# A change to a kernel

A Trainium2 kernel in raw Bass. Each change is traced through the code before it is run; then its result is given, and at the end why.

## The inputs

From the reference program:

~~~python
D_MODEL = 1024
BATCH = 1
SEQ = 512
DEPTH = 2
DEC_BATCH = 8
DEC_SEQ = 16
PAST_LEN = 128
CHUNK = 64
GROUP_W = D_MODEL // 4
HEAD_DIM = 64
N_HEADS_G = GROUP_W // HEAD_DIM
POOL_WINDOWS = (2, 4, 8, 16)
POOL_GW = GROUP_W // len(POOL_WINDOWS)
POOL_STATE = max(POOL_WINDOWS) - 1
CONV_W = 3
RWKV_DECAY_RANK = 32
RWKV_A_RANK = 32
RWKV_GATE_RANK = 64
RWKV_IN = 3 * GROUP_W + RWKV_DECAY_RANK + RWKV_A_RANK + RWKV_GATE_RANK
RWKV_SPLITS = (GROUP_W, 2 * GROUP_W, 3 * GROUP_W, 3 * GROUP_W + RWKV_DECAY_RANK,
               3 * GROUP_W + RWKV_DECAY_RANK + RWKV_A_RANK)
POOL_IN = GROUP_W
CONV_IN = 3 * GROUP_W
SB_IN = 3 * GROUP_W
PROJ_IN = POOL_IN + RWKV_IN + CONV_IN + SB_IN
PROJ_SPLITS = (POOL_IN, POOL_IN + RWKV_IN, POOL_IN + RWKV_IN + CONV_IN)
D_FF = 256 * ((8 * D_MODEL // 3 + 255) // 256)
Q_BLOCK = 128
RMS_EPS = 1e-6
GN_EPS = 64e-5
kernel_name = 'hybrid_stream_encoder_step'
_drawn_inputs = setup_inputs
def setup_inputs(seed: int = 0) -> dict:
    key = jax.random.key(seed)
    kk = jax.random.split(key, 32)
    L, D, G, H, N = DEPTH, D_MODEL, GROUP_W, N_HEADS_G, HEAD_DIM
    def nrm(i, shape, s):
        return jax.random.normal(kk[i], shape, jnp.float32) * s
    return {
        'x_prompt': nrm(0, (BATCH, SEQ, D), 1.0),
        'x_sample': nrm(1, (DEC_BATCH, DEC_SEQ, D), 1.0),
        'cache_sb_k': nrm(2, (L, DEC_BATCH, PAST_LEN, H, N), 1.0),
        'cache_sb_v': nrm(3, (L, DEC_BATCH, PAST_LEN, H, N), 1.0),
        'state_wkv': nrm(4, (L, DEC_BATCH, H, N, N), 0.5),
        'state_shift': nrm(5, (L, DEC_BATCH, RWKV_IN), 1.0),
        'state_conv': nrm(6, (L, DEC_BATCH, CONV_W - 1, G), 1.0),
        'state_pool': nrm(7, (L, DEC_BATCH, POOL_STATE, G), 1.0),
        'norm_g': 1.0 + nrm(8, (L, 6, D), 0.05),
        'ffn_w_gate': nrm(9, (L, 2, D, D_FF), D ** -0.5),
        'ffn_w_up': nrm(10, (L, 2, D, D_FF), D ** -0.5),
        'ffn_w_down': nrm(11, (L, 2, D_FF, D), D_FF ** -0.5),
        'w_in': nrm(12, (L, D, PROJ_IN), D ** -0.5),
        'w_out': nrm(13, (L, D, D), D ** -0.5),
        'pool_w': nrm(14, (L, len(POOL_WINDOWS), POOL_GW, POOL_GW), POOL_GW ** -0.5),
        'pool_scale': 1.0 + nrm(15, (L, G), 0.1),
        'rwkv_mu': jax.random.uniform(kk[16], (L, RWKV_IN), jnp.float32),
        'rwkv_w0': jax.random.uniform(kk[17], (L, G), jnp.float32, -6.0, -1.0),
        'rwkv_w2': nrm(18, (L, RWKV_DECAY_RANK, G), 0.1),
        'rwkv_a0': nrm(19, (L, G), 0.1),
        'rwkv_a2': nrm(20, (L, RWKV_A_RANK, G), 0.1),
        'rwkv_g2': nrm(21, (L, RWKV_GATE_RANK, G), RWKV_GATE_RANK ** -0.5),
        'rwkv_k_k': 1.0 + nrm(22, (L, G), 0.1),
        'rwkv_k_a': 1.0 + nrm(23, (L, G), 0.1),
        'rwkv_r_k': nrm(24, (L, H, N), 0.1),
        'rwkv_ln_w': 1.0 + nrm(25, (L, G), 0.05),
        'rwkv_ln_b': nrm(26, (L, G), 0.02),
        'conv_w': nrm(27, (L, CONV_W, G), CONV_W ** -0.5),
    }
def setup_inputs(seed=0):
    import zlib
    import numpy as np
    out = dict(_drawn_inputs(seed))
    spreads = {}
    factors = {'rwkv_ln_w': 3.159, 'rwkv_ln_b': 7.579}
    for name, (base, spread) in spreads.items():
        noise = np.random.default_rng([zlib.crc32(name.encode()), seed]).standard_normal(out[name].shape)
        drawn = base * np.exp(spread * noise) if base else spread * noise
        out[name] = __import__('jax').numpy.asarray(drawn.astype(out[name].dtype))
    for name, factor in factors.items():
        out[name] = (out[name] * factor).astype(out[name].dtype)
    return out
~~~

## The kernel

This version passes the check below. Parts that the changes do not touch are left out, as marked.

~~~python
import math
from contextlib import ExitStack
import concourse.bass as bass
from concourse import mybir
from concourse.alu_op_type import AluOpType as ALU
F32 = mybir.dt.float32
F32R = mybir.dt.float32r
ACT = mybir.ActivationFunctionType
P = 128
DEPTH, D, TP, NSTR, TS, PAST = 2, 1024, 512, 8, 16, 128
T = TP + NSTR * TS
TT = T // P
PT = TP // P
HALF = T // 2
DC = D // P
G = D // 4
GC = G // P
NH, HD = 4, 64
FF = 2816
FT = FF // P
RANKS = (32, 32, 64)
RWKV_IN = 3 * G + sum(RANKS)
RC = RWKV_IN // P
POOL_ST, CONV_W = 15, 3
PROJ = G + RWKV_IN + 6 * G
SLOTS = 8
CH = 64
NCH = P // CH
DECAY = math.exp(-0.5)
EPS, GN_EPS = 1e-6, 64e-5
W_RWKV = [8, 4, 5, 2, 3, 6, 7]
W_SB = [15, 16, 17, 18, 19, 20]
W_CONV = [9, 10, 11, 12, 13, 14]
W_POOL = [0, 1]
W_TILES = W_RWKV + W_CONV + W_POOL + W_SB
NW = len(W_TILES)
STATES_AT, DECAY_AT, A_AT, GATE_AT, KK_AT, BONUS_AT, TAILS_AT = 1, 3, 5, 7, 9, 11, 17
DOWN_CUTS = [(0, 8), (8, 15), (15, 22)]
FFN_BLOCKS = FT + len(DOWN_CUTS) * DC // 2
MIX_BLOCKS = [(NW + 1) // 2 + DC // 2, NW // 2 + DC // 2]
LAYER_BLOCKS = [2 * FFN_BLOCKS + m for m in MIX_BLOCKS]
VEC = {}
# ... lines 43 to 45 left out
NV = sum(c for _, c in VEC.values())
CON = {}
# ... lines 48 to 52 left out
NCON = sum(c for _, c in CON.values())
KEPT = CON["reset"][0]
def constants(np):
    t = np.zeros((P, NCON), np.float32)
    def put(name, a):
        at, n = CON[name]
        t[:, at:at + n] = a.reshape(P, n)
# ... lines 60 to 66 left out
    put("reset", np.tile(np.where(tok < TP, tok % CH != 0, (tok - TP) % TS != 0) * 1.0, (P, 1)))
# ... lines 68 to 77 left out
SAMPLE_LEVELS, PROMPT_LEVELS = 3, 5
UNITS = (PT + 1) * NH
def levels_before(l, tt):
    return l * (PT * PROMPT_LEVELS + SAMPLE_LEVELS) + tt * PROMPT_LEVELS
def inner_levels_before(l, tt):
    return l * (PT * (PROMPT_LEVELS - 1) + SAMPLE_LEVELS - 1) + tt * (PROMPT_LEVELS - 1)
def build(nc, io):
    es = ExitStack()
    with es:
        sems = {}
        def sem(name):
            if name not in sems:
                sems[name] = es.enter_context(nc.semaphore(name))
            return sems[name]
        def sb(name, shape, dt=F32, stack=es):
            return stack.enter_context(nc.sbuf_tensor(name, shape, dt))
        XT = sb("xT", [P, DC, T])
        RAW = [sb(f"w_raw{s}", [P, SLOTS, P]) for s in (0, 1)]
        WSP = [sb(f"w_split{s}", [P, 2, SLOTS, P], F32R) for s in (0, 1)]
        SCR = sb("scratch", [P, 2, T])
        ACC = sb("square_sums", [P, T])
        CONS = sb("consts", [P, KEPT])
        VROW = sb("vec_rows", [NV, P])
        LV = sb("layer_vecs", [P, NV])
        KA1 = sb("one_minus_k_a", [P, GC])
        COLS = sb("token_cols", [P, TT])
        EPSC = sb("eps_cols", [P, 3])
        SMALLW = sb("rank_weights", [P, G])
        scope = ExitStack()
        H = sb("h_split", [P, DC, 2, T], F32R, scope)
        scope.close()
        scope = ExitStack()
        Y = sb("y", [P, DC, T], stack=scope)
# ... lines 111 to 113 left out
        HID = sb("hidden_split", [P, FT, 2, T], F32R, scope)
        scope.close()
        scope = ExitStack()
        IO = sb("token_rows", [P, TT, D], stack=scope)
        scope.close()
        scope = ExitStack()
        YM = sb("y_mixer", [P, DC, T], stack=scope)
        scope.close()
        mix = ExitStack()
        XS = sb("xs", [P, RC, T], stack=mix)
        SBQ = sb("sb_qkv", [P, 6, T], stack=mix)
        CS = sb("decay_sum", [P, GC, T], stack=mix)
        CSP = sb("decay_sum_before", [P, GC, T], stack=mix)
        BA = sb("kk_a", [P, GC, T], stack=mix)
        KK = sb("kk", [P, GC, T], stack=mix)
        GA = sb("gate", [P, GC, T], stack=mix)
        BV = sb("bonus_v", [P, GC, T], stack=mix)
        scope = ExitStack()
        RWP = sb("rw_prompt", [P, RC, 1 + TP], stack=scope)
        RWS = sb("rw_sample", [P, RC, NSTR, 1 + TS], stack=scope)
        PBP = sb("pool_prompt", [P, GC, POOL_ST + TP], stack=scope)
        PBS = sb("pool_sample", [P, GC, NSTR, POOL_ST + TS], stack=scope)
        CV = sb("conv_in", [P, 6, T], stack=scope)
        ZP = sb("z_prompt", [P, GC, 2 + TP], stack=scope)
        ZS = sb("z_sample", [P, GC, NSTR, 2 + TS], stack=scope)
        RESET = sb("reset", [P, T], stack=scope)
        ICNT = sb("inv_counts", [P, GC, 16], stack=scope)
        IW = sb("inv_windows", [P, GC], stack=scope)
        scope.close()
        scope = ExitStack()
        VT = sb("v_rows", [P, TT, G], stack=scope)
        VC = sb("v_cache", [P, NSTR, G], stack=scope)
        KC = sb("k_cache", [P, NSTR, G], stack=scope)
        KCT = sb("k_cacheT", [P, GC, NSTR, PAST], stack=scope)
        QM = sb("q_masked", [P, GC, NSTR * (P + TS)], stack=scope)
        KE = sb("keep", [P, 2, TP + 8], stack=scope)
        AT = sb("attnT", [P, 2, 4, P], stack=scope)
        scope.close()
        scope = ExitStack()
        LTG = sb("beta_scores", [P, NH, 2, P], stack=scope)
        KTG = sb("kappa_scores", [P, NH, 2, P], stack=scope)
        X = sb("inv", [P, NH, P], stack=scope)
        XTR = sb("invT", [P, NH, P], stack=scope)
        NT = sb("level_blocks", [P, 2, NH, P], stack=scope)
        T1 = sb("level_product", [P, NH, P], stack=scope)
        AR = sb("alpha_rho_by_head", [P, 2, GC, 2, P], stack=scope)
        AFS = sb("alpha", [P, 2, GC, P], stack=scope)
        RFS = sb("rho", [P, 2, GC, P], stack=scope)
        PCS = sb("chunk_decay", [P, 2, GC, NSTR], stack=scope)
        BK = sb("beta_kappa", [P, 2, GC, P], stack=scope)
        TOK = sb("beta_kappa_v_rows", [P, 3, G], stack=scope)
        MVS = sb("mv", [P, G], stack=scope)
        RH = sb("rhs", [P, G], stack=scope)
        NU = sb("minus_u", [P, G], stack=scope)
        ST = sb("state_prompt", [P, GC, P], stack=scope)
        STS = sb("state_sample", [P, NSTR, GC, P], stack=scope)
        TRI = sb("triangles", [P, 2, P], stack=scope)
        LEV1 = sb("level1_mask", [P, P], stack=scope)
        LEV = sb("level_masks", [P, 6, P], stack=scope)
        ROWM = sb("row_masks", [P, NSTR], stack=scope)
        scope.close()
        mix.close()
        IDENT = CONS[:, CON["ident"][0]:CON["ident"][0] + P]
        ONES = CONS[:, CON["ones"][0]:CON["ones"][0] + P]
        HEADS = CONS[:, CON["headones"][0]:CON["headones"][0] + P]
        SEE = [CONS[:, CON[n][0]:CON[n][0] + P] for n in ("see_prompt", "see_sample")]
        PS = es.enter_context(nc.psum_tensor("ps", [P, 8, 512], F32))
        PSF = PS[:].rearrange("p b n -> p (b n)")
        def pset(q):
            return PS[:, 2 * q:2 * q + 2, 0:HALF]
        def halves(ap):
            return ap.rearrange("p (a n) -> p a n", a=2)
        def vec(name, c):
            return LV[:, VEC[name][0] + c:VEC[name][0] + c + 1]
        SGB, HB = SCR[:, 0, :], SCR[:, 1, :]
        SQR = [SCR[:, 0, :], ACC[:, :]]
        STIN = BV[:].rearrange("p g t -> p (g t)")[:, 0:RWKV_IN]
        STIN2 = KK[:].rearrange("p g t -> p (g t)")
        PW = ACC[:, 0:2 * P].rearrange("p (g n) -> p g n", g=2)
        CVF = CV[:].rearrange("p s t -> p (s t)")
        TAIL = SCR[:].rearrange("p s t -> p (s t)")
        OUTS = RWP[:].rearrange("p c t -> p (c t)")
        KT = SCR[:].rearrange("p s t -> p (s t)").rearrange("p (i n) -> p i n", i=TT)
        KCF = KC[:].rearrange("p b n -> p (b n)")
        SIG = KCF[:, 0:2 * TP].rearrange("p (s n) -> p s n", s=2)
        AW = KCF[:, 2 * TP:4 * TP].rearrange("p (s n) -> p s n", s=2)
        EXPS = SCR[:].rearrange("p s t -> p (s t)")[:, 0:3 * G].rearrange("p (k g n) -> p k g n", k=3, g=GC)
        BP = SCR[:].rearrange("p s t -> p (s t)")[:, 3 * G:5 * G].rearrange("p (k g n) -> p k g n", k=2, g=GC)
        SBF = SBQ[:].rearrange("p s t -> p (s t)")
        SN = SBF[:, 0:NSTR * G].rearrange("p (b g n) -> p b g n", b=NSTR, g=GC)
        NM = SBF[:, NSTR * G:NSTR * G + 2 * 512].rearrange("p (k b n) -> p k b n", k=2, b=NSTR)
        block = es.enter_context(nc.Block())
        def base(l, s, seg):
            return l * LAYER_BLOCKS[s] + (0, FFN_BLOCKS, FFN_BLOCKS + MIX_BLOCKS[s])[seg]
# ... lines 208 to 213 left out
            def load_block(s, k, src, n=SLOTS):
                sp.wait_ge(sem(f"hi_ready{s}"), k + 1)
                sp.wait_ge(sem(f"lo_ready{s}"), k + 1)
                sp.sem_inc(sem("slot_seen"), 1)
                sp.dma_start(RAW[s][:, 0:n, :], src).then_inc(sem(f"raw_loaded{s}"), 16)
            def load_ffn(l, f):
                k0, k1 = base(l, 0, 2 * f), base(l, 1, 2 * f)
                with sp.Fori(0, FT) as j:
                    load_block(0, k0 + j, w_gu_v[0][l, f, :, :, bass.ds(j * P, P)])
                    load_block(1, k1 + j, w_gu_v[1][l, f, :, :, bass.ds(j * P, P)])
                with sp.Fori(0, DC // 2) as i:
                    for m in (0, 1):
                        for b, (r0, r1) in enumerate(DOWN_CUTS):
                            q = m * 3 + b
                            load_block(q % 2, base(l, q % 2, 2 * f) + FT + i * 3 + q // 2,
                                       w_dn_v[l, f, :, r0:r1, bass.ds((i * 2 + m) * P, P)], r1 - r0)
# ... lines 230 to 234 left out
                sp.wait_ge(sem("vec_ready"), l + 1)
# ... lines 236 to 253 left out
                        sp.wait_ge(sem("y_added"), 1 + (l * 3 + 1) * DC)
# ... lines 255 to 321 left out
            def low(s, k):
                pool.wait_ge(sem(f"hi_ready{s}"), k + 2)
                nc.gpsimd.tensor_tensor(WSP[s][:, 1], RAW[s][:], WSP[s][:, 0].bitcast(F32), ALU.subtract).then_inc(sem(f"lo_ready{s}"), 1)
# ... lines 325 to 352 left out
        def _(act):
            A = nc.scalar.activation
            def round_weights(s, k):
                act.wait_ge(sem(f"raw_loaded{s}"), 16 * (k + 1))
                act.wait_ge(sem(f"block_used{s}"), k)
                A(WSP[s][:, 0], RAW[s][:], ACT.Copy).then_inc(sem(f"hi_ready{s}"), 1)
            def after_block(s, k):
                act.wait_ge(sem(f"block_used{s}"), k + 1)
                round_weights(s, k + 1)
            def prenorm(p):
                for c in range(DC):
                    act.wait_ge(sem("x_ready"), p * DC + c + 1)
                    if c >= 2:
                        act.wait_ge(sem("squares_summed"), p * DC + c - 1)
                    A(SQR[c % 2], XT[:, c, :], ACT.Square).then_inc(sem("squares"), 1)
                act.wait_ge(sem("squares_summed"), (p + 1) * DC)
                A(COLS[:], PS[:, 7, 0:TT], ACT.Sqrt, bias=EPSC[:, 0:1], scale=1.0 / D).then_inc(sem("pre_root"), 1)
                for c in range(DC):
                    act.wait_ge(sem("h_full"), p * DC + c + 1)
                    A(H[:, c, 0, :], SCR[:, c % 2, :], ACT.Copy).then_inc(sem("h_hi"), 1)
            def y_tiles(p, blocks, Y=Y):
                with act.Fori(0, DC // 2) as i:
                    for m in (0, 1):
                        blk = blocks(i, m)
                        for s, k in blk[:-1]:
                            after_block(s, k)
                        s, k = blk[-1]
                        after_block(s, k)
                        act.wait_ge(sem("y_copied"), 3 + p * DC + i * 2 + m)
                        act.wait_ge(sem("y_added"), 1 + p * DC + i * 2 + m)
                        A(SGB, Y[:, i * 2 + m, :], ACT.Square).then_inc(sem("y_squares"), 1)
            def postnorm(p, half):
                act.wait_ge(sem("post_summed"), p + 1)
                four = 4.0 if half else 1.0
                A(COLS[:], PS[:, 7, 0:TT], ACT.Sqrt, bias=EPSC[:, 1:2] if half else EPSC[:, 0:1], scale=four / D).then_inc(sem("post_root"), 1)
            def ffn(l, f):
                n = l * 2 + f
                with act.Fori(0, FT // 2) as i:
                    for jj in (0, 1):
                        j = i * 2 + jj
                        k0, k1 = base(l, 0, 2 * f) + j, base(l, 1, 2 * f) + j
                        act.wait_ge(sem("block_used0"), k0 + 1)
                        act.wait_ge(sem("hidden"), 2 + n * FT + j)
                        A(halves(SGB), pset(2 * jj), ACT.Silu).then_inc(sem("silu"), 1)
                        round_weights(0, k0 + 1)
                        after_block(1, k1)
                        act.wait_ge(sem("hidden"), 3 + n * FT + j)
                        A(HID[:, j, 0, :], HB, ACT.Copy).then_inc(sem("hidden_hi"), 1)
                y_tiles(l * 3 + 2 * f, lambda i, m: [((m * 3 + b) % 2, base(l, (m * 3 + b) % 2, 2 * f) + FT + i * 3 + (m * 3 + b) // 2) for b in range(3)])
                postnorm(l * 3 + 2 * f, True)
            act.wait_ge(sem("zeroed"), 1)
            nc.scalar.copy(EPSC[:, 2:3], EPSC[:, 0:1]).then_inc(sem("silu"), 1)
            act.drain()
            nc.scalar.copy(EPSC[:, 2:3], EPSC[:, 0:1]).then_inc(sem("y_squares"), 1)
            act.drain()
            nc.scalar.copy(EPSC[:, 2:3], EPSC[:, 0:1]).then_inc(sem("u_out"), 1)
            for name in ("silu", "u_out", "hi_ready0", "hi_ready1"):
                act.sem_inc(sem(name), 1)
            round_weights(0, 0)
            round_weights(1, 0)
            with act.Fori(0, DEPTH) as l:
                prenorm(l * 3)
                ffn(l, 0)
                prenorm(l * 3 + 1)
                for t, w in enumerate(W_TILES):
                    k = base(l, t % 2, 1) + t // 2
                    act.wait_ge(sem(f"block_used{t % 2}"), k + 1)
                    src = pset(t % 2)
                    if w in W_RWKV or w in W_POOL:
# ... lines 422 to 424 left out
                        A(dp[:, c, pre + HALF:pre + TP], src[:, 1, 0:TP - HALF], ACT.Copy)
                        A(ds[:, c, :, pre:], src[:, 1, TP - HALF:HALF].rearrange("p (b t) -> p b t", b=NSTR), ACT.Copy).then_inc(sem("u_out"), 1)
                    else:
                        dst = SBQ[:, w - W_SB[0], :] if w in W_SB else CV[:, w - W_CONV[0], :]
                        A(halves(dst), src, ACT.Copy).then_inc(sem("u_out"), 1)
                    round_weights(t % 2, k + 1)
                    if t == DECAY_AT - 1:
                        act.wait_ge(sem("ranks_shifted"), l + 1)
                        A(XS[0:32, 6, :], XS[0:32, 6, :], ACT.Tanh)
                        A(XS[64:128, 6, :], XS[64:128, 6, :], ACT.Sigmoid)
                        act.drain().then_inc(sem("gates_ready"), 1)
                    if t == DECAY_AT:
                        act.wait_ge(sem("decay_in"), l + 1)
                        for o in range(GC):
                            A(halves(CS[:, o, :]), pset(2 + o), ACT.Sigmoid, bias=vec("w0", o))
                        act.drain().then_inc(sem("decay_ready"), 1)
                    if t == A_AT:
                        act.wait_ge(sem("a_in"), l + 1)
# ... lines 443 to 467 left out
                def attnT_out(u):
                    act.wait_ge(sem("attn_turned"), l * UNITS + u + 1)
                    if u >= 2:
                        act.wait_ge(sem("attn_done"), l * UNITS + u - 1)
                    nb = (u // NH + 1) if u < PT * NH else 2
                    A(AT[:, u % 2, 0:nb, :], PS[:, 2 + u % 2, 0:nb * P].rearrange("p (b n) -> p b n", b=nb), ACT.Copy).then_inc(sem("attnT_out"), 1)
# ... lines 474 to 489 left out
                def exps(tt):
                    ts = slice(tt * P, (tt + 1) * P)
                    A(EXPS[:, 0], CS[:, :, ts], ACT.Exp, scale=-DECAY)
                    A(EXPS[:, 1], CS[:, :, ts], ACT.Exp, scale=DECAY)
                    A(EXPS[:, 2], CSP[:, :, ts], ACT.Exp, scale=-DECAY)
                    act.drain().then_inc(sem("exps_ready"), 1)
                exps(0)
                for tt in range(TT):
# ... lines 498 to 506 left out
                    for v in range(SAMPLE_LEVELS if sample else PROMPT_LEVELS):
                        for a in (0, 1):
                            act.wait_ge(sem(f"t1_in{a}"), levels_before(l, tt) + v + 1)
                            A(T1[:, 2 * a:2 * a + 2, :], PS[:, 4 + 2 * a, 0:256].rearrange("p (h n) -> p h n", h=2), ACT.Copy).then_inc(sem(f"t1_out{a}"), 1)
                    if not sample:
                        for c in range(NCH):
                            act.wait_ge(sem("u_in"), l * (PT * NCH + 1) + tt * NCH + c + 1)
                            A(NU[64 * c:64 * c + 64, :], PS[64 * c:64 * c + 64, 1, 0:G], ACT.Copy, scale=-1.0).then_inc(sem("u_done"), 1)
                    else:
                        act.wait_ge(sem("stateT_in"), l + 1)
                        A(STS[:].rearrange("p b g n -> p (b g n)"), PSF[:, 0:2048], ACT.Copy).then_inc(sem("stateT_out"), 1)
                        act.wait_ge(sem("state_rhs_in"), l + 1)
                        A(T1[:].rearrange("p h n -> p (h n)")[:, 0:G], PS[:, 4, 0:G], ACT.Copy).then_inc(sem("state_rhs_out"), 1)
                        act.wait_ge(sem("u_in"), l * (PT * NCH + 1) + PT * NCH + 1)
                        A(NU[:, :], PS[:, 1, 0:G], ACT.Copy, scale=-1.0).then_inc(sem("u_done"), 1)
                    act.wait_ge(sem("yr_in"), q + 1)
                    A(CSP[:, :, ts], PS[:, 2:4, 0:P], ACT.Copy).then_inc(sem("yr_out"), 1)
                    if tt == PT - 1:
                        act.wait_ge(sem("prompt_state_in"), l + 1)
                        A(ST[:], PS[:, 4, 0:G].rearrange("p (g n) -> p g n", g=2), ACT.Copy).then_inc(sem("prompt_state_out"), 1)
                    if sample:
                        act.wait_ge(sem("sample_state_in"), l + 1)
                        A(SBF[:, 0:2048], PSF[:, 0:2048], ACT.Copy).then_inc(sem("sample_state_out"), 1)
                act.wait_ge(sem("var_in"), l + 1)
                A(SCR[:].rearrange("p g (a n) -> p (g a) n", a=2), PS[:, 4:8, 0:HALF], ACT.Sqrt, bias=EPSC[:, 2:3], scale=1.0 / HD).then_inc(sem("var_root"), 1)
                act.wait_ge(sem("yr_ready"), l + 1)
                A(H[:, 2:4, 0, :], SCR[:], ACT.Copy).then_inc(sem("yr_hi"), 1)
                y_tiles(l * 3 + 1, lambda i, m: [(m, base(l, m, 1) + ((NW + 1) // 2, NW // 2)[m] + i)], YM)
                postnorm(l * 3 + 1, False)
                prenorm(l * 3 + 2)
                ffn(l, 1)
            for i in range(TT):
                act.wait_ge(sem("rows_in"), i + 1)
                A(IO[:, i, :], PSF[:, (i % 2) * 1024:(i % 2) * 1024 + 1024], ACT.Copy).then_inc(sem("out_rows"), 1)
        @block.vector
        def _(dve):
            V = nc.vector
            fence = dve.drain
            def prenorm(p):
                dve.wait_ge(sem("pre_root"), p + 1)
                rstd_rows()
                dve.wait_ge(sem("pre_spread"), p + 1)
                def full(c):
                    V.scalar_tensor_tensor(out=SCR[:, c % 2, :], in0=XT[:, c, :], scalar=vec("norm_g", norm_index + c),
                                           in1=PSF[:, 2048:2048 + T], op0=ALU.mult, op1=ALU.mult).then_inc(sem("h_full"), 1)
                full(0)
                for c in range(DC):
                    if c + 1 < DC:
                        full(c + 1)
                    fence()
                    dve.wait_ge(sem("h_hi"), p * DC + c + 1)
                    V.tensor_tensor(H[:, c, 1, :], SCR[:, c % 2, :], H[:, c, 0, :].bitcast(F32), ALU.subtract)
                    fence().then_inc(sem("h_ready"), 1)
            def rstd_rows():
                V.reciprocal(COLS[:], COLS[:])
                fence()
                V.tensor_tensor(ACC[:].rearrange("p (i n) -> p i n", i=TT), IDENT.unsqueeze(1).broadcast_to([P, TT, P]),
                                COLS[:].unsqueeze(2).broadcast_to([P, TT, P]), ALU.mult).then_inc(sem("diagonals"), 1)
            def y_tiles(p, blocks, Y=Y):
                V.memset(ACC[:], 0.0)
                fence()
                with dve.Fori(0, DC // 2) as i:
                    for m in (0, 1):
                        s, k = blocks(i, m)[-1]
                        dve.wait_ge(sem(f"block_used{s}"), k + 1)
                        V.tensor_copy(halves(Y[:, i * 2 + m, :]), pset(m)).then_inc(sem("y_copied"), 1)
                        dve.wait_ge(sem("y_squares"), 2 + p * DC + i * 2 + m)
                        V.tensor_tensor(ACC[:], ACC[:], SGB, ALU.add)
                        fence().then_inc(sem("y_added"), 1)
            def postnorm(p, Y=Y):
                dve.wait_ge(sem("post_root"), p + 1)
                rstd_rows()
                dve.wait_ge(sem("post_spread"), p + 1)
                for c in range(DC):
                    V.tensor_tensor(HB, Y[:, c, :], PSF[:, 2048:2048 + T], ALU.mult)
                    fence()
                    V.scalar_tensor_tensor(out=XT[:, c, :], in0=HB, scalar=vec("norm_g", norm_index + c), in1=XT[:, c, :],
                                           op0=ALU.mult, op1=ALU.add)
                    fence().then_inc(sem("x_ready"), 1)
            def ffn(l, f):
                n = l * 2 + f
                with dve.Fori(0, FT // 2) as i:
                    for jj in (0, 1):
                        j = i * 2 + jj
                        dve.wait_ge(sem("silu"), 3 + n * FT + j)
                        dve.wait_ge(sem("block_used1"), base(l, 1, 2 * f) + j + 1)
                        V.tensor_tensor(halves(HB), halves(SGB), pset(2 * jj + 1), ALU.mult)
                        fence().then_inc(sem("hidden"), 1)
                        dve.wait_ge(sem("hidden_hi"), n * FT + j + 1)
                        V.tensor_tensor(HID[:, j, 1, :], HB, HID[:, j, 0, :].bitcast(F32), ALU.subtract)
                        fence().then_inc(sem("hidden_split"), 1)
            V.memset(EPSC[:, 0:1], EPS)
            V.memset(EPSC[:, 1:2], 4 * EPS)
            V.memset(EPSC[:, 2:3], EPS)
            fence().then_inc(sem("zeroed"), 1)
            dve.wait_ge(sem("silu"), 2)
            dve.wait_ge(sem("y_squares"), 1)
            dve.wait_ge(sem("u_out"), 2)
            V.memset(EPSC[:, 2:3], GN_EPS)
            fence().then_inc(sem("hidden"), 1)
            fence().then_inc(sem("y_copied"), 1)
            for name in ("hidden", "y_copied", "y_added", "vec_ready"):
                dve.sem_inc(sem(name), 1)
            for i in range(TT):
                dve.wait_ge(sem("x_turned"), i + 1)
                V.tensor_copy(XT[:, :, i * P:(i + 1) * P], PSF[:, (i % 2) * 1024:(i % 2) * 1024 + 1024].rearrange("p (c n) -> p c n", c=DC))
                fence().then_inc(sem("x_placed"), 1)
            fence().then_inc(sem("x_ready"), DC)
            with dve.Fori(0, DEPTH) as l:
                dve.wait_ge(sem("vec_turned"), l + 1)
                V.tensor_copy(LV[:], PS[:, 6, 0:NV])
                fence()
                V.tensor_scalar(KA1[:], LV[:, VEC["k_a"][0]:VEC["k_a"][0] + GC], -1.0, 1.0, ALU.mult, ALU.add)
                fence().then_inc(sem("vec_ready"), 1)
                norm_index = 0
                prenorm(l * 3)
                ffn(l, 0)
                y_tiles(l * 3, lambda i, m: [((m * 3 + b) % 2, base(l, (m * 3 + b) % 2, 0) + FT + i * 3 + (m * 3 + b) // 2) for b in range(3)])
                norm_index = DC
# ... lines 626 to 639 left out
                for t in range(len(W_RWKV)):
                    c = W_RWKV[t] - GC
                    dve.wait_ge(sem("u_out"), 2 + l * NW + t + 1)
                    xp, xs = XS[:, c, 0:TP], XS[:, c, TP:T].rearrange("p (b t) -> p b t", b=NSTR)
                    V.tensor_tensor(xp, RWP[:, c, 0:TP], RWP[:, c, 1:1 + TP], ALU.subtract)
# ... lines 645 to 658 left out
                R_, K_, V_ = XS[:, 0:2, :], XS[:, 2:4, :], XS[:, 4:6, :]
# ... lines 660 to 688 left out
                dve.wait_ge(sem("u_out"), 2 + l * NW + len(W_RWKV) + len(W_CONV))
# ... lines 690 to 707 left out
                dve.wait_ge(sem("u_out"), 2 + l * NW + len(W_RWKV) + len(W_CONV) + len(W_POOL))
# ... lines 709 to 717 left out
                NP, NSX = POOL_ST + TP, POOL_ST + TS
                DIF = CVF[:, 0:GC * T].rearrange("p (g t) -> p g t", g=GC)
# ... lines 720 to 781 left out
                def operands(tt):
                    ts = slice(tt * P, (tt + 1) * P)
                    dve.wait_ge(sem("exps_ready"), l * TT + tt + 1)
                    EP, EN, EPP = EXPS[:, 0], EXPS[:, 1], EXPS[:, 2]
                    per = TS if tt == PT else CH
                    n = P // per
                    AF, RF, PC = AFS[:, tt % 2], RFS[:, tt % 2], PCS[:, tt % 2]
# ... lines 789 to 809 left out
                for tt in range(TT):
# ... lines 811 to 813 left out
                    AF, RF, PC = AFS[:, tt % 2], RFS[:, tt % 2], PCS[:, tt % 2]
# ... lines 815 to 820 left out
                    def by_head(ap):
                        return ap.rearrange("p (h n) -> p h n", n=P)
                    def every_head(ap, n=NH):
                        return ap.unsqueeze(1).broadcast_to([P, n, P])
# ... lines 825 to 908 left out
                dve.wait_ge(sem("wkv_stored"), (l + 1) * 8 * 16)
                y_tiles(l * 3 + 1, lambda i, m: [(m, base(l, m, 1) + ((NW + 1) // 2, NW // 2)[m] + i)], YM)
                norm_index = 3 * DC
                postnorm(l * 3 + 1, YM)
                norm_index = 4 * DC
                prenorm(l * 3 + 2)
                ffn(l, 1)
                y_tiles(l * 3 + 2, lambda i, m: [((m * 3 + b) % 2, base(l, (m * 3 + b) % 2, 2) + FT + i * 3 + (m * 3 + b) // 2) for b in range(3)])
                norm_index = 5 * DC
                postnorm(l * 3 + 2)
        @block.tensor
        def _(pe):
            MM = nc.tensor.matmul
            def turn(out, in_):
                return nc.tensor.transpose(out, in_, IDENT[0:in_.shape[0], 0:in_.shape[0]])
            def split_product(q, s, slot, mov, first, last):
                hi, lo = WSP[s][:, 0, slot, :], WSP[s][:, 1, slot, :]
                for a in (0, 1):
                    out = PS[:, 2 * q + a, 0:HALF]
                    cols = slice(a * HALF, (a + 1) * HALF)
                    MM(out, hi, mov[:, 0, cols], start=first, stop=False)
                    MM(out, hi, mov[:, 1, cols], start=False, stop=False)
                    end = MM(out, lo, mov[:, 0, cols], start=False, stop=last)
                return end
            def token_sums(src, first, last):
                for i in range(TT):
                    end = MM(PS[:, 7, i:i + 1], src[:, i * P:(i + 1) * P], ONES[:, 0:1], start=first and i == 0, stop=last, skip_group_check=True)
                return end
            def spread():
                MM(PS[:, 4, :], ONES, ACC[:, 0:512], start=True, stop=True)
                return MM(PS[:, 5, 0:P], ONES, ACC[:, 512:T], start=True, stop=True)
            def prenorm(p):
                for c in range(DC):
                    pe.wait_ge(sem("squares"), p * DC + c + 1)
                    token_sums(SQR[c % 2], c == 0, c == DC - 1).then_inc(sem("squares_summed"), 1)
                pe.wait_ge(sem("diagonals"), 2 * p + 1)
                spread().then_inc(sem("pre_spread"), 1)
            def postnorm(p):
                pe.wait_ge(sem("y_added"), 1 + (p + 1) * DC)
                token_sums(ACC[:], True, True).then_inc(sem("post_summed"), 1)
                pe.wait_ge(sem("diagonals"), 2 * p + 2)
                spread().then_inc(sem("post_spread"), 1)
            def from_h(q, s, k, p, wait_h):
                pe.wait_ge(sem(f"lo_ready{s}"), k + 2)
                for c in range(DC):
                    if wait_h:
                        pe.wait_ge(sem("h_ready"), p * DC + c + 1)
                    end = split_product(q, s, c, H[:, c], c == 0, c == DC - 1)
                end.then_inc(sem(f"block_used{s}"), 1)
            def ffn(l, f):
                n, p = l * 2 + f, l * 3 + 2 * f
                with pe.Fori(0, FT // 2) as i:
                    for jj in (0, 1):
                        j = i * 2 + jj
                        pe.wait_ge(sem("silu"), 1 + n * FT + j)
                        from_h(2 * jj, 0, base(l, 0, 2 * f) + j, p, jj == 0)
                        pe.wait_ge(sem("hidden"), 1 + n * FT + j)
                        from_h(2 * jj + 1, 1, base(l, 1, 2 * f) + j, p, False)
                with pe.Fori(0, DC // 2) as i:
                    for m in (0, 1):
                        pe.wait_ge(sem("y_copied"), 1 + p * DC + i * 2 + m)
                        pe.wait_ge(sem("hidden"), 1 + n * FT + FT)
                        for b, (r0, r1) in enumerate(DOWN_CUTS):
                            s = (m * 3 + b) % 2
                            pe.wait_ge(sem(f"lo_ready{s}"), base(l, s, 2 * f) + FT + i * 3 + (m * 3 + b) // 2 + 2)
                            if m == 0:
                                pe.wait_ge(sem("hidden_split"), n * FT + r1)
                            for r in range(r0, r1):
                                end = split_product(m, s, r - r0, HID[:, r], r == 0, r == FT - 1)
                            end.then_inc(sem(f"block_used{s}"), 1)
                postnorm(p)
# ... lines 980 to 988 left out
            with pe.Fori(0, DEPTH) as l:
                pe.wait_ge(sem("vec_loaded"), (l + 1) * len(VEC) * 16)
                turn(PS[:, 6, 0:NV], VROW[:]).then_inc(sem("vec_turned"), 1)
                prenorm(l * 3)
                ffn(l, 0)
                prenorm(l * 3 + 1)
                def rank_product(lo, hi):
                    for o in range(GC):
                        for a in (0, 1):
                            end = MM(PS[:, 2 * (2 + o) + a, 0:HALF], SMALLW[lo:hi, o * P:(o + 1) * P], XS[lo:hi, 6, a * HALF:(a + 1) * HALF], start=True, stop=True)
                    return end
                def head_sums(src, q):
                    for g in range(GC):
                        for a in (0, 1):
                            end = MM(PS[:, 2 * (q + g) + a, 0:HALF], HEADS, src[:, g, a * HALF:(a + 1) * HALF], start=True, stop=True)
                    return end
                for t in range(NW):
                    pe.wait_ge(sem("u_out"), 1 + l * NW + t)
                    from_h(t % 2, t % 2, base(l, t % 2, 1) + t // 2, l * 3 + 1, t == 0)
                    if t == STATES_AT:
# ... lines 1009 to 1083 left out
                def turn_attn(u):
                    nb = (u // NH + 1) if u < PT * NH else 2
                    pe.wait_ge(sem("attn_ready"), l * UNITS + u + 1)
                    if u >= 2:
                        pe.wait_ge(sem("attnT_out"), l * UNITS + u - 1)
                    for b in range(nb):
                        end = turn(PS[:, 2 + u % 2, b * P:(b + 1) * P], AW[:, u % 2, b * P:(b + 1) * P])
                    end.then_inc(sem("attn_turned"), 1)
# ... lines 1092 to 1118 left out
                def heads():
                    for h in range(NH):
                        yield h, h // 2, h % 2, slice(h * HD, (h + 1) * HD), slice(64 * (h % 2), 64 * (h % 2) + 64)
                for tt in range(TT):
# ... lines 1123 to 1127 left out
                    AF, RF = AFS[:, tt % 2], RFS[:, tt % 2]
# ... lines 1129 to 1256 left out
                for m in (0, 1):
                    pe.wait_ge(sem(f"lo_ready{m}"), base(l, m, 1) + kb[m] + 2)
                    for c in range(DC):
                        if c not in rule_rows:
# ... lines 1261 to 1266 left out
                with pe.Fori(1, DC // 2) as i:
                    for m in (0, 1):
                        pe.wait_ge(sem("y_copied"), 1 + (l * 3 + 1) * DC + i * 2 + m)
                        from_h(m, m, base(l, m, 1) + kb[m] + i, l * 3 + 1, False)
                postnorm(l * 3 + 1)
                prenorm(l * 3 + 2)
                ffn(l, 1)
            pe.wait_ge(sem("x_ready"), (DEPTH * 3 + 1) * DC)
            for i in range(TT):
                if i >= 2:
# ... lines 1277 to 1281 left out
_INS = ["x_prompt", "x_sample", "cache_sb_k", "cache_sb_v", "state_wkv", "state_shift", "state_conv", "state_pool",
# ... lines 1283 to 1285 left out
_OUTS = [("y_prompt", (1, TP, D)), ("y_sample", (NSTR, TS, D)),
# ... lines 1287 to 1292 left out
def kernel(**inputs):
# ... lines 1294 to 1298 left out
    for name in _INS:
        a = _np.ascontiguousarray(inputs[name])
        arrays[f"in_{name}"] = a
        io[name] = nc.dram_tensor(f"in_{name}", a.shape, mybir.dt.from_np(a.dtype), kind="ExternalInput").ap()
    arrays["in_consts"] = constants(_np)
    io["consts"] = nc.dram_tensor("in_consts", (P, NCON), F32, kind="ExternalInput").ap()
    for name, shape in _OUTS:
        io[name] = nc.dram_tensor(f"out_{name}", shape, F32, kind="ExternalOutput").ap()
# ... lines 1307 to 1310 left out
~~~

## The check

Each version is built for the chip and then run in the instruction-level simulator with its race detector on. The run must end, and the outputs must be finite and agree with the reference within bounds. A version can fail by a data race, a semaphore race, a deadlock, NaN or inf, wrong values, a read of memory that it has not written, or a refusal by the build. The simulator fills memory that was never written with NaN and refuses most reads of bytes that still belong to an earlier tile.

## Change 1, to the kernel above

~~~diff
--- before.py
+++ after.py
@@ -359,16 +359,21 @@
             def after_block(s, k):
                 act.wait_ge(sem(f"block_used{s}"), k + 1)
                 round_weights(s, k + 1)
-            def prenorm(p):
-                for c in range(DC):
-                    act.wait_ge(sem("x_ready"), p * DC + c + 1)
-                    if c >= 2:
-                        act.wait_ge(sem("squares_summed"), p * DC + c - 1)
-                    A(SQR[c % 2], XT[:, c, :], ACT.Square).then_inc(sem("squares"), 1)
+            def x_squares(p, gain=None):
+                for k in range(DC):
+                    c = DC - 1 - k
+                    act.wait_ge(sem("x_ready"), p * DC + k + 1)
+                    if gain is not None:
+                        A(H[:, c, 0, :], XT[:, c, :], ACT.Copy, scale=vec("norm_g", gain + c)).then_inc(sem("h_hi"), 1)
+                    if k >= 2:
+                        act.wait_ge(sem("squares_summed"), p * DC + k - 1)
+                    A(SQR[k % 2], XT[:, c, :], ACT.Square).then_inc(sem("squares"), 1)
                 act.wait_ge(sem("squares_summed"), (p + 1) * DC)
                 A(COLS[:], PS[:, 7, 0:TT], ACT.Sqrt, bias=EPSC[:, 0:1], scale=1.0 / D).then_inc(sem("pre_root"), 1)
+            def prenorm(l, p):
+                x_squares(p)
                 for c in range(DC):
-                    act.wait_ge(sem("h_full"), p * DC + c + 1)
+                    act.wait_ge(sem("h_full"), l * DC + c + 1)
                     A(H[:, c, 0, :], SCR[:, c % 2, :], ACT.Copy).then_inc(sem("h_hi"), 1)
             def y_tiles(p, blocks, Y=Y):
                 with act.Fori(0, DC // 2) as i:
@@ -391,29 +396,25 @@
                     for jj in (0, 1):
                         j = i * 2 + jj
                         k0, k1 = base(l, 0, 2 * f) + j, base(l, 1, 2 * f) + j
-                        act.wait_ge(sem("block_used0"), k0 + 1)
-                        act.wait_ge(sem("hidden"), 2 + n * FT + j)
-                        A(halves(SGB), pset(2 * jj), ACT.Silu).then_inc(sem("silu"), 1)
-                        round_weights(0, k0 + 1)
+                        after_block(0, k0)
+                        act.wait_ge(sem("gate_scaled"), 3 + n * FT + j)
+                        A(SGB, SGB, ACT.Silu).then_inc(sem("silu"), 1)
                         after_block(1, k1)
-                        act.wait_ge(sem("hidden"), 3 + n * FT + j)
+                        act.wait_ge(sem("hidden"), 1 + n * FT + j)
                         A(HID[:, j, 0, :], HB, ACT.Copy).then_inc(sem("hidden_hi"), 1)
                 y_tiles(l * 3 + 2 * f, lambda i, m: [((m * 3 + b) % 2, base(l, (m * 3 + b) % 2, 2 * f) + FT + i * 3 + (m * 3 + b) // 2) for b in range(3)])
                 postnorm(l * 3 + 2 * f, True)
             act.wait_ge(sem("zeroed"), 1)
-            nc.scalar.copy(EPSC[:, 2:3], EPSC[:, 0:1]).then_inc(sem("silu"), 1)
-            act.drain()
-            nc.scalar.copy(EPSC[:, 2:3], EPSC[:, 0:1]).then_inc(sem("y_squares"), 1)
-            act.drain()
-            nc.scalar.copy(EPSC[:, 2:3], EPSC[:, 0:1]).then_inc(sem("u_out"), 1)
-            for name in ("silu", "u_out", "hi_ready0", "hi_ready1"):
-                act.sem_inc(sem(name), 1)
+            act.sem_inc(sem("u_out"), 2)
+            for s in (0, 1):
+                act.sem_inc(sem(f"hi_ready{s}"), 1)
             round_weights(0, 0)
             round_weights(1, 0)
             with act.Fori(0, DEPTH) as l:
-                prenorm(l * 3)
+                act.wait_ge(sem("vec_ready"), l + 2)
+                x_squares(l * 3, 0)
                 ffn(l, 0)
-                prenorm(l * 3 + 1)
+                prenorm(l, l * 3 + 1)
                 for t, w in enumerate(W_TILES):
                     k = base(l, t % 2, 1) + t // 2
                     act.wait_ge(sem(f"block_used{t % 2}"), k + 1)
@@ -533,7 +534,7 @@
                 A(H[:, 2:4, 0, :], SCR[:], ACT.Copy).then_inc(sem("yr_hi"), 1)
                 y_tiles(l * 3 + 1, lambda i, m: [(m, base(l, m, 1) + ((NW + 1) // 2, NW // 2)[m] + i)], YM)
                 postnorm(l * 3 + 1, False)
-                prenorm(l * 3 + 2)
+                x_squares(l * 3 + 2, 4 * DC)
                 ffn(l, 1)
             for i in range(TT):
                 act.wait_ge(sem("rows_in"), i + 1)
@@ -570,42 +571,58 @@
                         s, k = blocks(i, m)[-1]
                         dve.wait_ge(sem(f"block_used{s}"), k + 1)
                         V.tensor_copy(halves(Y[:, i * 2 + m, :]), pset(m)).then_inc(sem("y_copied"), 1)
-                        dve.wait_ge(sem("y_squares"), 2 + p * DC + i * 2 + m)
+                        dve.wait_ge(sem("y_squares"), 1 + p * DC + i * 2 + m)
                         V.tensor_tensor(ACC[:], ACC[:], SGB, ALU.add)
                         fence().then_inc(sem("y_added"), 1)
-            def postnorm(p, Y=Y):
+            def h_low(p, k, gain):
+                c = DC - 1 - k
+                dve.wait_ge(sem("h_hi"), p * DC + k + 1)
+                V.scalar_tensor_tensor(out=H[:, c, 1, :], in0=XT[:, c, :], scalar=vec("norm_g", gain + c), in1=H[:, c, 0, :].bitcast(F32),
+                                       op0=ALU.mult, op1=ALU.subtract).then_inc(sem("h_ready"), 1)
+            def postnorm(p, Y=Y, gain=None):
                 dve.wait_ge(sem("post_root"), p + 1)
                 rstd_rows()
                 dve.wait_ge(sem("post_spread"), p + 1)
-                for c in range(DC):
+                for k in range(DC):
+                    c = DC - 1 - k
                     V.tensor_tensor(HB, Y[:, c, :], PSF[:, 2048:2048 + T], ALU.mult)
                     fence()
                     V.scalar_tensor_tensor(out=XT[:, c, :], in0=HB, scalar=vec("norm_g", norm_index + c), in1=XT[:, c, :],
                                            op0=ALU.mult, op1=ALU.add)
                     fence().then_inc(sem("x_ready"), 1)
+                    if gain is not None and k >= 1:
+                        h_low(p + 1, k - 1, gain)
+                if gain is not None:
+                    h_low(p + 1, DC - 1, gain)
+            def rstd_kept(p):
+                dve.wait_ge(sem("pre_root"), p + 1)
+                rstd_rows()
+                dve.wait_ge(sem("pre_spread"), p + 1)
+                V.tensor_copy(ACC[:], PSF[:, 3072:3072 + T])
+                fence().then_inc(sem("rstd_out"), 1)
             def ffn(l, f):
                 n = l * 2 + f
                 with dve.Fori(0, FT // 2) as i:
                     for jj in (0, 1):
                         j = i * 2 + jj
-                        dve.wait_ge(sem("silu"), 3 + n * FT + j)
+                        dve.wait_ge(sem("block_used0"), base(l, 0, 2 * f) + j + 1)
+                        V.tensor_tensor(halves(SGB), pset(2 * jj), halves(ACC[:]), ALU.mult).then_inc(sem("gate_scaled"), 1)
                         dve.wait_ge(sem("block_used1"), base(l, 1, 2 * f) + j + 1)
-                        V.tensor_tensor(halves(HB), halves(SGB), pset(2 * jj + 1), ALU.mult)
+                        V.tensor_tensor(halves(HB), pset(2 * jj + 1), halves(ACC[:]), ALU.mult).then_inc(sem("up_scaled"), 1)
+                        fence()
+                        dve.wait_ge(sem("silu"), 1 + n * FT + j)
+                        V.tensor_tensor(HB, HB, SGB, ALU.mult)
                         fence().then_inc(sem("hidden"), 1)
                         dve.wait_ge(sem("hidden_hi"), n * FT + j + 1)
                         V.tensor_tensor(HID[:, j, 1, :], HB, HID[:, j, 0, :].bitcast(F32), ALU.subtract)
                         fence().then_inc(sem("hidden_split"), 1)
             V.memset(EPSC[:, 0:1], EPS)
             V.memset(EPSC[:, 1:2], 4 * EPS)
-            V.memset(EPSC[:, 2:3], EPS)
+            V.memset(EPSC[:, 2:3], GN_EPS)
             fence().then_inc(sem("zeroed"), 1)
-            dve.wait_ge(sem("silu"), 2)
-            dve.wait_ge(sem("y_squares"), 1)
-            dve.wait_ge(sem("u_out"), 2)
-            V.memset(EPSC[:, 2:3], GN_EPS)
-            fence().then_inc(sem("hidden"), 1)
-            fence().then_inc(sem("y_copied"), 1)
-            for name in ("hidden", "y_copied", "y_added", "vec_ready"):
+            for name in ("y_copied", "gate_scaled", "up_scaled"):
+                dve.sem_inc(sem(name), 2)
+            for name in ("y_added", "vec_ready"):
                 dve.sem_inc(sem(name), 1)
             for i in range(TT):
                 dve.wait_ge(sem("x_turned"), i + 1)
@@ -618,8 +635,9 @@
                 fence()
                 V.tensor_scalar(KA1[:], LV[:, VEC["k_a"][0]:VEC["k_a"][0] + GC], -1.0, 1.0, ALU.mult, ALU.add)
                 fence().then_inc(sem("vec_ready"), 1)
-                norm_index = 0
-                prenorm(l * 3)
+                for k in range(DC):
+                    h_low(l * 3, k, 0)
+                rstd_kept(l * 3)
                 ffn(l, 0)
                 y_tiles(l * 3, lambda i, m: [((m * 3 + b) % 2, base(l, (m * 3 + b) % 2, 0) + FT + i * 3 + (m * 3 + b) // 2) for b in range(3)])
                 norm_index = DC
@@ -909,9 +927,8 @@
                 dve.wait_ge(sem("wkv_stored"), (l + 1) * 8 * 16)
                 y_tiles(l * 3 + 1, lambda i, m: [(m, base(l, m, 1) + ((NW + 1) // 2, NW // 2)[m] + i)], YM)
                 norm_index = 3 * DC
-                postnorm(l * 3 + 1, YM)
-                norm_index = 4 * DC
-                prenorm(l * 3 + 2)
+                postnorm(l * 3 + 1, YM, 4 * DC)
+                rstd_kept(l * 3 + 2)
                 ffn(l, 1)
                 y_tiles(l * 3 + 2, lambda i, m: [((m * 3 + b) % 2, base(l, (m * 3 + b) % 2, 2) + FT + i * 3 + (m * 3 + b) // 2) for b in range(3)])
                 norm_index = 5 * DC
@@ -934,20 +951,20 @@
                 for i in range(TT):
                     end = MM(PS[:, 7, i:i + 1], src[:, i * P:(i + 1) * P], ONES[:, 0:1], start=first and i == 0, stop=last, skip_group_check=True)
                 return end
-            def spread():
-                MM(PS[:, 4, :], ONES, ACC[:, 0:512], start=True, stop=True)
-                return MM(PS[:, 5, 0:P], ONES, ACC[:, 512:T], start=True, stop=True)
+            def spread(bank):
+                MM(PS[:, bank, :], ONES, ACC[:, 0:512], start=True, stop=True)
+                return MM(PS[:, bank + 1, 0:P], ONES, ACC[:, 512:T], start=True, stop=True)
             def prenorm(p):
                 for c in range(DC):
                     pe.wait_ge(sem("squares"), p * DC + c + 1)
                     token_sums(SQR[c % 2], c == 0, c == DC - 1).then_inc(sem("squares_summed"), 1)
                 pe.wait_ge(sem("diagonals"), 2 * p + 1)
-                spread().then_inc(sem("pre_spread"), 1)
+                spread(4).then_inc(sem("pre_spread"), 1)
             def postnorm(p):
                 pe.wait_ge(sem("y_added"), 1 + (p + 1) * DC)
                 token_sums(ACC[:], True, True).then_inc(sem("post_summed"), 1)
                 pe.wait_ge(sem("diagonals"), 2 * p + 2)
-                spread().then_inc(sem("post_spread"), 1)
+                spread(4).then_inc(sem("post_spread"), 1)
             def from_h(q, s, k, p, wait_h):
                 pe.wait_ge(sem(f"lo_ready{s}"), k + 2)
                 for c in range(DC):
@@ -957,17 +974,36 @@
                 end.then_inc(sem(f"block_used{s}"), 1)
             def ffn(l, f):
                 n, p = l * 2 + f, l * 3 + 2 * f
-                with pe.Fori(0, FT // 2) as i:
+                for s in (0, 1):
+                    pe.wait_ge(sem(f"lo_ready{s}"), base(l, s, 2 * f) + 2)
+                for k in range(DC):
+                    c = DC - 1 - k
+                    pe.wait_ge(sem("squares"), p * DC + k + 1)
+                    token_sums(SQR[k % 2], k == 0, k == DC - 1).then_inc(sem("squares_summed"), 1)
+                    pe.wait_ge(sem("h_ready"), p * DC + k + 1)
+                    end = split_product(0, 0, c, H[:, c], k == 0, k == DC - 1)
+                    if k % 2:
+                        split_product(1, 1, DC - 1 - k // 2, H[:, DC - 1 - k // 2], k == 1, False)
+                end.then_inc(sem("block_used0"), 1)
+                for c in reversed(range(DC // 2)):
+                    end = split_product(1, 1, c, H[:, c], False, c == 0)
+                end.then_inc(sem("block_used1"), 1)
+                pe.wait_ge(sem("diagonals"), 2 * p + 1)
+                spread(6).then_inc(sem("pre_spread"), 1)
+                from_h(2, 0, base(l, 0, 2 * f) + 1, p, False)
+                pe.wait_ge(sem("rstd_out"), n + 1)
+                from_h(3, 1, base(l, 1, 2 * f) + 1, p, False)
+                with pe.Fori(1, FT // 2) as i:
                     for jj in (0, 1):
                         j = i * 2 + jj
-                        pe.wait_ge(sem("silu"), 1 + n * FT + j)
-                        from_h(2 * jj, 0, base(l, 0, 2 * f) + j, p, jj == 0)
-                        pe.wait_ge(sem("hidden"), 1 + n * FT + j)
+                        pe.wait_ge(sem("gate_scaled"), 1 + n * FT + j)
+                        from_h(2 * jj, 0, base(l, 0, 2 * f) + j, p, False)
+                        pe.wait_ge(sem("up_scaled"), 1 + n * FT + j)
                         from_h(2 * jj + 1, 1, base(l, 1, 2 * f) + j, p, False)
                 with pe.Fori(0, DC // 2) as i:
                     for m in (0, 1):
                         pe.wait_ge(sem("y_copied"), 1 + p * DC + i * 2 + m)
-                        pe.wait_ge(sem("hidden"), 1 + n * FT + FT)
+                        pe.wait_ge(sem("up_scaled"), 2 + n * FT + FT)
                         for b, (r0, r1) in enumerate(DOWN_CUTS):
                             s = (m * 3 + b) % 2
                             pe.wait_ge(sem(f"lo_ready{s}"), base(l, s, 2 * f) + FT + i * 3 + (m * 3 + b) // 2 + 2)
@@ -989,7 +1025,6 @@
             with pe.Fori(0, DEPTH) as l:
                 pe.wait_ge(sem("vec_loaded"), (l + 1) * len(VEC) * 16)
                 turn(PS[:, 6, 0:NV], VROW[:]).then_inc(sem("vec_turned"), 1)
-                prenorm(l * 3)
                 ffn(l, 0)
                 prenorm(l * 3 + 1)
                 def rank_product(lo, hi):
@@ -1269,7 +1304,6 @@
                         pe.wait_ge(sem("y_copied"), 1 + (l * 3 + 1) * DC + i * 2 + m)
                         from_h(m, m, base(l, m, 1) + kb[m] + i, l * 3 + 1, False)
                 postnorm(l * 3 + 1)
-                prenorm(l * 3 + 2)
                 ffn(l, 1)
             pe.wait_ge(sem("x_ready"), (DEPTH * 3 + 1) * DC)
             for i in range(TT):
~~~

### Trace

1. The hunks, in order.
   - ACT: `prenorm(p)` splits into `x_squares(p, gain)` (chunks descending; with a gain it writes `H[:, c, 0, :]` and bumps `h_hi`) and `prenorm(l, p)`, whose `h_full` wait is now `l * DC + c + 1`.
   - ACT `ffn`: waits on `gate_scaled`, Silu in place on SGB; `hidden` threshold 1.
   - ACT start: three seed copies go; `u_out` gets 2 and each `hi_ready` gets 1.
   - ACT layer: `vec_ready` wait, `x_squares` before both ffns.
   - DVE: `y_squares` threshold 1; `h_low`, descending `postnorm`, `rstd_kept` (banks 6, 7 into ACC), new ffn body with `up_scaled`; new seeds.
   - DVE layer: both ffn prenorms are replaced.
   - PE: `spread(bank)`, a peeled first pair in `ffn`, loop from 1, new waits; two `prenorm` calls go.

2. Seeds. `y_copied` was 1+1 and is 2. `y_added`, `vec_ready` and each `hi_ready` remain 1, and `u_out` remains 2. `silu`, `hidden` and `y_squares` start at 0. ACT Silu `gate_scaled` wait `3 + n*FT + j`: with seed 2, value 3 is j=0's increment; j=21, n=3 needs 90 = 2+88. DVE `silu` wait at j=0 is 1, and so is ACT's `hidden` wait. `y_squares` at p=0 first tile is 1. All match. Other waits on these names in left-out lines cannot be checked; no guess is made.

3. EPSC. The old dance wrote EPS, let ACT copy, then wrote GN_EPS. Now `V.memset(EPSC[:, 2:3], GN_EPS)` precedes the fence that bumps `zeroed`, which ACT waits for. Every ACT writer of that column is gone, so the waits removed with the copies protected nothing else.

4. x chunk order. `postnorm` at k=0 finishes XT chunk 7 and bumps `x_ready`; ACT at k=0 takes c=7 on `p*DC + 1`. At k=3 both use c=4, at k=7 c=0. The first p sees `x_ready` = 8 in one go. The mixer call of `x_squares` also descends, and the sum of squares has no order. The mixer H chunks stay ascending on ACT, DVE and PE. `h_full` now has only one producer call per layer, 8 per layer, matching `l * DC`.

5. `h_hi` and `h_ready`. Each p gives 8 of each: `h_low(p + 1, k - 1, gain)` waits for `(p+1)*DC + k`, the increment for descending index k-1. PE waits `p*DC + k + 1` and reads `H[:, 7-k]`. The increment sits on the `h_low` instruction itself, so it fires on completion.

6. Does writing H during `postnorm` destroy Y? H and Y are opened at one base by the printed scopes; whether YM shares it depends on lines 111 to 113. In the worst case H chunk c spans 5120 bytes at 5120c, which is Y rows 2c and 2c+1. When chunk c's `x_ready` fires, rows c to 7 are read and fenced. Since 2c ≥ c, the rows hit are finished: c=7 hits none, c=3 hits 6 and 7, c=0 hits 0 and 1. The low write one trip later hits 2c+1. At the layer change ACT additionally waits `vec_ready` l+2, after the whole postnorm. The descending order closes this either way.

7. LV reads. ACT now scales by `vec("norm_g", ...)`. At l=0 the wait is 2: seed 1 plus the fence after LV is written. At l=1 it is 3. Before DVE rewrites LV, ACT's `x_squares(l*3+2, 4*DC)` reads are completed, because `h_low` waited for each `h_hi`. `gain + c` reaches 39 of 48 columns. The Copy takes a [P,1] scale operand; the Trainium skill says activation scale may be a per-partition pointer.

8. SQR buffers. SQR[0] is SCR row 0 and SQR[1] is ACC. In `postnorm` DVE uses HB, SCR row 1, so no overlap. ACT first writes ACC at k=1, after `x_ready`, which follows `post_spread`, hence PE's read of the diagonals is complete. At k=2 the wait is `squares_summed` p*DC+1, the sum of k=0. Fine.

9. Peeled PE pair. Group in banks 0,1: k=0 starts, k=7 stops, chunks 7 to 0. Group in banks 2,3: k=1 chunk 7 with start, k=3 chunk 6, k=5 chunk 5, k=7 chunk 4; then 3, 2, 1, 0, stop at 0. Eight chunks, none twice. Token sums use bank 7, so no start clears another group's bits. `end` for `block_used0` is block 0's last matmul; what follows it reads slot 1 only. `lo_ready{s}` is awaited at base+2 for both slots before use.

10. PSUM hand-offs. ACT reads bank 7 for `pre_root`; PE overwrites it in `spread(6)` only after `diagonals` 2p+1, which follows `pre_root`. Bank 6 held the turned vectors; DVE's LV copy precedes that diagonal. In `ffn(l, 1)` DVE still reads banks 4,5 in postnorm while PE fills 0 to 3 and 7; `from_h(2, ...)` into 4,5 follows the same diagonal. `PSF[:, 3072:3712]` is bank 6 plus 128 columns of bank 7, exactly what spread wrote. `from_h(3, ...)` into 6,7 waits `rstd_out` n+1, bumped after the copy's fence.

11. FFN loop on PE. At j=2, `gate_scaled` must be 3+n*FT: j=0 has been read from banks 0,1. At j=21 the threshold is 22+n*FT, tile 19 read. `up_scaled` is the same. Down products wait `2 + n*FT + FT`, all 22 ups read; the gate reads precede them and j=20's pair is fenced. Closed.

12. SGB, HB and ACC in the loop. SGB at j+1 is rewritten after DVE has waited `silu` and fenced its product. HB at j+1 follows `hidden_hi` j+1. HB×SGB comes after a fence and the silu wait. ACC is read by DVE alone until `y_tiles` clears it, after a fence. Each tensor_tensor has at most one PSUM input. Arithmetic: (x·g)W times rstd on both gate and up equals the normalized product; hi and lo both hold x·g unscaled.

13. Deadlock? DVE `h_low` k-1 needs `h_hi` k. ACT gets there after the square of k-2, which needs sums 0 to k-4; PE reaches those with `h_ready` up to k-4, already given. Then `pre_root`, diagonals, spread, copy run in line. PE's j=1 in slot 1 needs ACT's `after_block(1, k1)`, behind Silu 0, behind the gate at j=0, which needs only `block_used0` and the ACC copy before `rstd_out`. No cycle. The last mixer `after_block` has already rounded both first ffn blocks.

14. Weighing: no fault follows from printed lines. The riskiest new access is ACT's write of H while Y may still be read; the descending `c = DC - 1 - k` with the fenced `x_ready` closes it. Remaining doubt lies in left-out waits on reseeded semaphores. The forecast is a pass.

Verdict before the run: it passes the check (chance of passing: 85 in 100).

### Result

The version passed the check.

## Why change 1 passed

A near version failed with a data race:

~~~text
RaceCondition: Single-core race (core 0)
READ(layer_vecs) without proper synchronization with prior op WRITE(layer_vecs) which is DVE instruction #9, but this READ is only synchronized with DVE instructions through #8.
Prior Instruction I-2436 : DVE TensorCopy wait:S[vec_turned]>=R[DVE_tmp_2433] out=[dt.float32@layer_vecs_set:[[77, 128], [1, 77]]] in=[dt.float32@ps_set+3072:[[4096, 128], [1, 77]]] 
[cut]
~~~

From that version to this one:

~~~diff
--- before.py
+++ after.py
@@ -412,4 +412,5 @@
             round_weights(1, 0)
             with act.Fori(0, DEPTH) as l:
+                act.wait_ge(sem("vec_ready"), l + 2)
                 x_squares(l * 3, 0)
                 ffn(l, 0)
~~~

The change gives ACT a new early read of `layer_vecs`: `A(H[:, c, 0, :], XT[:, c, :], ACT.Copy, scale=vec("norm_g", gain + c))`. The old ACT prenorm squared XT and waited for `h_full`, whose DVE producer had already read LV; the gain was applied on DVE, behind its own LV copy and fence.

The near version lacks only `act.wait_ge(sem("vec_ready"), l + 2)`. What remains is `x_ready`, raised by DC before DVE enters the layer loop. The message fits: the writer is DVE instruction #9, a TensorCopy out of `ps_set+3072`, which is bank 6 and `V.tensor_copy(LV[:], PS[:, 6, 0:NV])`. Three EPSC memsets and five XT copies make eight before it, and the read is synchronized only through #8. The reader is cut from the message; likely it is the first scaled Copy.

With the line, `vec_ready` reaches 2 at l=0 (seed 1 plus the increment behind the LV fences) and 3 at l=1. Without it at l=1, `x_ready` rises chunk by chunk in the previous postnorm, so ACT could also use the old gains (not run). The second call, `x_squares(l * 3 + 2, 4 * DC)`, needs no new wait, since LV already holds that layer. The deciding rule, that a cross-engine read needs a wait on a semaphore raised once the write is complete, is in the Trainium skill; the message shows that this READ was not synchronized with the WRITE.

On a chip. No chip run of this version is shown, and a pass in the simulator leaves that open.

The trace in hindsight. Step 7 decided it: it recounted the `vec_ready` thresholds 2 and 3 and placed the LV write before the increment. Step 14 ranked the write of H over Y as the riskiest access; step 6 closes that by the descending order. Step 13 asks for more than the code needs in "with `h_ready` up to k-4", if k-4 is read as an index: PE adds sum k-4 before it waits for that `h_ready`, so index k-5 (a count of k-4) suffices. The step still holds, since index k-4 is already given, and there is no cycle. Steps 2 and 6 leaned on left-out lines: other waits on the reseeded semaphores, and YM sharing H's base. The pass settles the first for the simulator.

To carry over. When a change moves a per-channel gain onto another engine, check that the reader waits on a semaphore raised after that layer's vectors are written; readiness of the data operand may come earlier.
